# A change to a kernel

A Trainium2 kernel in raw Bass for eight cores. Each change is traced through the code before it is run; then its result is given, and at the end why.

## The inputs

From the reference program:

~~~python
D_MODEL = 1024
BATCH = 16
SEQ = 2048
DEPTH = 1
LRU_WIDTH = D_MODEL
LRU_BLOCKS = 8
LRU_BLOCK_DIM = LRU_WIDTH // LRU_BLOCKS
CONV_WIDTH = 4
LRU_C = 8.0
HG_WIDTH = D_MODEL
HG_EXPAND = 128
HG_HEADS = HG_WIDTH // HG_EXPAND
HG_HEAD_V = HG_WIDTH // HG_HEADS
CHUNK = 64
HG_SCALE = HG_EXPAND ** -0.5
N_BRANCH = 2
EPS = 1e-6
IN_COLS = 2 * LRU_WIDTH + 4 * HG_WIDTH + N_BRANCH * D_MODEL
SPLITS = [LRU_WIDTH, 2 * LRU_WIDTH, 2 * LRU_WIDTH + HG_WIDTH, 2 * LRU_WIDTH + 2 * HG_WIDTH,
          2 * LRU_WIDTH + 3 * HG_WIDTH, 2 * LRU_WIDTH + 4 * HG_WIDTH]
kernel_name = "hybrid_hawk_hgrn2_gated_block"
def setup_inputs(seed: int = 0) -> dict:
    key = jax.random.key(seed)
    ks = jax.random.split(key, 20)
    f32 = jnp.float32
    nrm = lambda k, shape, scale: jax.random.normal(k, shape, f32) * scale
    x = jax.random.normal(ks[0], (BATCH, SEQ, D_MODEL), f32)
    w_in = nrm(ks[1], (DEPTH, D_MODEL, IN_COLS), D_MODEL ** -0.5)
    b_merge = nrm(ks[2], (DEPTH, N_BRANCH * D_MODEL), 0.01)
    conv_w = nrm(ks[3], (DEPTH, CONV_WIDTH, LRU_WIDTH), CONV_WIDTH ** -0.5)
    conv_b = nrm(ks[4], (DEPTH, LRU_WIDTH), 0.01)
    rg_wx = nrm(ks[5], (DEPTH, LRU_BLOCKS, LRU_BLOCK_DIM, LRU_BLOCK_DIM), LRU_BLOCK_DIM ** -0.5)
    rg_bx = nrm(ks[6], (DEPTH, LRU_BLOCKS, LRU_BLOCK_DIM), 0.01)
    rg_wa = nrm(ks[7], (DEPTH, LRU_BLOCKS, LRU_BLOCK_DIM, LRU_BLOCK_DIM), LRU_BLOCK_DIM ** -0.5)
    rg_ba = nrm(ks[8], (DEPTH, LRU_BLOCKS, LRU_BLOCK_DIM), 0.01)
    u = jax.random.uniform(ks[9], (DEPTH, LRU_WIDTH), f32, minval=0.9, maxval=0.999)
    a0 = u ** (1.0 / LRU_C)
    rg_lambda = jnp.log(a0) - jnp.log1p(-a0)
    hg_lb_logits = nrm(ks[10], (DEPTH + 1, HG_WIDTH), 0.1)
    hg_norm_g = 1.0 + nrm(ks[11], (DEPTH, HG_HEAD_V), 0.05)
    proj_a = nrm(ks[12], (DEPTH, LRU_WIDTH, D_MODEL), LRU_WIDTH ** -0.5)
    proj_b = nrm(ks[13], (DEPTH, HG_WIDTH, D_MODEL), HG_WIDTH ** -0.5)
    w_out = nrm(ks[14], (DEPTH, D_MODEL, D_MODEL), D_MODEL ** -0.5)
    norm_g = 1.0 + nrm(ks[15], (DEPTH, D_MODEL), 0.05)
    final_norm_g = 1.0 + nrm(ks[16], (D_MODEL,), 0.05)
    return {"x": x, "w_in": w_in, "b_merge": b_merge, "conv_w": conv_w, "conv_b": conv_b,
            "rg_wx": rg_wx, "rg_bx": rg_bx, "rg_wa": rg_wa, "rg_ba": rg_ba, "rg_lambda": rg_lambda,
            "hg_lb_logits": hg_lb_logits, "hg_norm_g": hg_norm_g, "proj_a": proj_a, "proj_b": proj_b,
            "w_out": w_out, "norm_g": norm_g, "final_norm_g": final_norm_g}
~~~

## The kernel

This version passes the check below. Parts that the changes do not touch are left out, as marked.

~~~python
import numpy as np
import concourse.bass as bass
import concourse.mybir as mybir
from concourse.bass_utils import run_bass_kernel_spmd
F32 = mybir.dt.float32
BF16 = mybir.dt.bfloat16
AF = mybir.ActivationFunctionType
ALU = mybir.AluOpType
D = 1024
SEQ = 2048
NB = 2
TT = 512
NT = SEQ // TT
NTILES = NB * NT
NCH = 8
EPS = 1e-6
LRU_C = 8.0
HG_SCALE = 128.0 ** -0.5
NSLOT = 14
RESIDENT = 8
XLAT = 8000.0
GATES0 = (4, 4, 4, 4)
I1_FIRST = 2
LAST_X = [(NTILES - 1, 2), (NTILES - 1, 3)]
RAWQ = []
RAWF = []
FIRST_GATES = [("gma", 0, e) for e in range(8)] + [("gmb", 0, e) for e in range(8)]
AB = 3000.0
BD0 = 0.43
LOOK = 14
FB = 90000.0
LN_HALF = -0.6931471805599453
P_NG = 0
P_CW = 8
P_CB = 40
P_BX = 48
P_BA = 56
P_LAM = 64
P_L0 = 72
P_L1 = 80
P_HG = 88
P_BM = 89
NPAR = 105
W_IN_COLS = {"xa": 0, "ga": 1024, "q": 2048, "f": 3072, "i": 4096, "gb": 5120, "gma": 6144, "gmb": 7168}
FM = ["xa", "q", "f", "ga", "gb", "gma", "gmb", "pa", "pb"]
TM = ["i", "wo"]
PIECES = [(n, m) for n in FM for m in range(8)] + [(n, e) for n in TM for e in range(8)]
PIDX = {ne: k for k, ne in enumerate(PIECES)}
NP = len(PIECES)
RESIDENT_PIECES = [PIDX["i", e] for e in range(4)] + [PIDX["wo", e] for e in range(RESIDENT - 4)]
PLAN = (3, 3, 0, 4, 2, 4, 3, 1, 4, 2, 3, 4, 3, 4, 2, 3)
STORE = {k: PLAN[n % len(PLAN)] for n, k in enumerate(k for k in range(NP) if k not in RESIDENT_PIECES)}
ENGINES = ("pe", "act", "dve", "pool", "sp")
T_SIG, T_SILU, T_LE = 1, 2, 3
class Buf:
    __slots__ = ("name", "last_w", "readers")
    def __init__(self, name):
        self.name = name
        self.last_w = None
        self.readers = []
class Bank:
    __slots__ = ("name", "last_w", "readers", "users", "left", "phys", "index", "free_at", "pool")
    def __init__(self, pool):
        self.name = "bank"
        self.pool = pool
        self.index = 0
        self.last_w = None
        self.readers = []
        self.users = []
        self.left = 0
        self.phys = None
        self.free_at = 0.0
    @property
    def f32(self):
        return self.phys[:, :]
    @property
    def b16(self):
        return self.phys[:, :].bitcast(BF16)
class Fixed(Buf):
    __slots__ = ("phys",)
    def __init__(self, phys, name):
        Buf.__init__(self, name)
        self.phys = phys
class Op:
    __slots__ = ("eng", "fn", "deps", "order", "succ", "dma_sem", "nbytes", "sig", "need_sig", "cost", "table",
                 "key", "npred", "ready", "end", "seq", "bias", "banks", "chain", "takes", "lat")
    def __init__(self, eng, fn, dma_sem, cost, table, nbytes, bias, seq):
        self.eng = eng
        self.fn = fn
# ... lines 90 to 92 left out
        self.dma_sem = dma_sem
        self.nbytes = nbytes
        self.sig = None
        self.need_sig = False
        self.cost = cost
# ... lines 98 to 108 left out
class Prog:
    HOP = {"pe": 270.0, "act": 220.0, "dve": 180.0, "pool": 150.0, "sp": 100.0}
    OWN = {"pe": 0.0, "act": 200.0, "dve": 180.0, "pool": 150.0, "sp": 0.0}
    DMA_LAT = 2000.0
    DMA_RATE = 308.0
    TABLE = 1300.0
    TABLE_PEN = 9000.0
    TABLE_IDLE = 300.0
    LE_BATCH = 2500.0
    LE_HOLD = 0.0
    def __init__(self, pools):
        self.all = []
        self.pools = pools
        self.ops = {e: [] for e in ENGINES}
        self.chains = {}
    def emit(self, eng, fn, reads=(), writes=(), dma_sem=None, cost=100.0, table=0, nbytes=0, bias=0.0, chain=None, after=(), lat=0.0):
        op = Op(eng, fn, dma_sem, cost, table, nbytes, bias, len(self.all))
        op.lat = lat
        deps = {}
        for b in reads:
            if b.last_w is not None:
                deps[id(b.last_w)] = b.last_w
        for b in writes:
            if b.last_w is not None:
                deps[id(b.last_w)] = b.last_w
            for r in b.readers:
                deps[id(r)] = r
        for d in after:
            deps[id(d)] = d
        for d in deps.values():
            if d.eng == "pe" and eng == "pe":
                op.order.append(d)
            else:
                op.deps.append(d)
                d.need_sig = True
        op.chain = chain
        if chain is not None:
            prev = self.chains.get(chain)
            if prev is not None and id(prev) not in deps:
                op.order.append(prev)
            self.chains[chain] = op
        for b in reads:
            b.readers.append(op)
        for b in writes:
            b.last_w = op
            b.readers = []
        for b in list(reads) + list(writes):
            if isinstance(b, Bank):
                if not b.users:
                    op.takes = b
                b.users.append(op)
                op.banks.append(b)
        if dma_sem is not None:
            op.need_sig = True
        self.all.append(op)
        return op
    def hop(self, a, b):
        if a.dma_sem is not None:
            return 60.0
        if a.eng == b.eng:
            return self.OWN[a.eng]
        return self.HOP[a.eng]
    def arrange(self):
# ... lines 172 to 185 left out
        for p, l in seq.items():
            k = len(self.pools[p])
            for n in range(len(l) - k):
                for u in l[n].users:
                    if u.eng != "pe" and u is not l[n].users[0]:
                        virt[id(u)] = l[n + k].users[0]
        for op in reversed(self.all):
            own = op.cost if op.dma_sem is None else self.DMA_LAT + op.lat + op.nbytes / self.DMA_RATE
            after = 0.0
            for s, lag in op.succ:
# ... lines 196 to 215 left out
        def starts(o):
            if o.takes is not None:
                l = idle[o.takes.pool]
                if not l:
                    return None
                return max(o.ready, min(i[0] for i in l))
            return o.ready
        def pick(e):
# ... lines 224 to 234 left out
            stay = [(v, o) for v, o in c if not o.table or o.table == table]
            move = [(v, o) for v, o in c if o.table and o.table != table]
            if move and table != T_LE and move[0][1].bias < FB:
                first = min(v for v, o in move)
                if sum(o.cost for v, o in move if v <= max(first, now) + 100.0) < self.LE_BATCH:
# ... lines 240 to 247 left out
            if s0 is None:
                return t1, s1
            if t0 <= t1 + self.TABLE_IDLE and not (s1.key < s0.key - self.TABLE_PEN and t1 <= t0):
                return t0, s0
            return t1, s1
        while left:
            best = None
            for e in ENGINES:
                got = pick(e)
                if got is not None and (best is None or got[0] < best[0]):
                    best = (got[0], e, got[1])
            t, e, op = best
# ... lines 260 to 274 left out
            start = t
            if op.table and op.table != table:
                start += self.TABLE
                table = op.table
            free[e] = start + op.cost
            if op.dma_sem is not None:
                took = op.nbytes / self.DMA_RATE
                now = start + op.cost
                dma_free = max(dma_free, now) + took
                if e == "sp":
                    sp_free = max(sp_free, now) + min(2 * took, dma_free - now)
                    op.end = min(sp_free, dma_free) + self.DMA_LAT + op.lat
# ... lines 287 to 304 left out
    def finalize(self, nc, block, engine_sems, out_ops):
# ... lines 306 to 323 left out
        def run(e, engobj):
            waited = {}
            for op in self.ops[e]:
# ... lines 327 to 337 left out
                if op.sig is not None:
                    ins.then_inc(op.sig[0], op.sig[2])
            if e == "sp":
                for sem, val in finals.values():
                    engobj.wait_ge(sem, val)
        @block.tensor
        def _(eng):
            run("pe", eng)
        @block.scalar
        def _(eng):
            run("act", eng)
        @block.vector
        def _(eng):
            run("dve", eng)
        @block.gpsimd
        def _(eng):
            run("pool", eng)
        @block.sync
        def _(eng):
            run("sp", eng)
class Ring:
    def __init__(self, tiles, name):
        self.tiles = tiles
        self.bufs = [Buf("%s%d" % (name, i)) for i in range(len(tiles))]
        self.n = 0
    def take(self):
        i = self.n % len(self.tiles)
        self.n += 1
        return self.tiles[i], self.bufs[i], i
def build_nc():
    nc = bass.Bass("TRN2", target_bir_lowering=False)
    dram = {}
    dram["x"] = nc.dram_tensor("x", [NB * SEQ, D], F32, kind="ExternalInput").ap()
    dram["xt"] = nc.dram_tensor("xt", [NTILES, 128, NCH, TT], F32, kind="ExternalInput").ap()
    dram["wpk"] = nc.dram_tensor("wpk", [NP, 128, 1024], F32, kind="ExternalInput").ap()
    dram["rg_wx"] = nc.dram_tensor("rg_wx", [128, 8, 128], F32, kind="ExternalInput").ap()
    dram["rg_wa"] = nc.dram_tensor("rg_wa", [128, 8, 128], F32, kind="ExternalInput").ap()
    dram["params"] = nc.dram_tensor("params", [128, NPAR], F32, kind="ExternalInput").ap()
    dram["fng"] = nc.dram_tensor("fng", [128, D], F32, kind="ExternalInput").ap()
    dram["consts"] = nc.dram_tensor("consts", [128, 256], F32, kind="ExternalInput").ap()
    dram["y"] = nc.dram_tensor("y", [NB * SEQ, D], F32, kind="ExternalOutput").ap()
    dram["wbf"] = nc.dram_tensor("wbf", [NP, 128, 1024], BF16, kind="Internal").ap()
    _build(nc, dram)
    return nc
def _build(nc, dram):
    from contextlib import ExitStack
    with ExitStack() as es:
        def sb(name, shape, dt):
            return es.enter_context(nc.sbuf_tensor(name, shape, dt))
        def sem(name):
            return es.enter_context(nc.semaphore(name))
        def ring(name, n, shape, dt):
            return Ring([sb("%s%d" % (name, i), shape, dt) for i in range(n)], name)
        PS = [es.enter_context(nc.psum_tensor("PS%d" % i, [128, 512], F32)) for i in range(8)]
        WS = [sb("WS%d" % i, [128, 1024], BF16) for i in range(NSLOT)]
        WR = [sb("WR%d" % i, [128, 1024], BF16) for i in range(RESIDENT)]
        P = Prog({"d": PS[0:4], "b": PS[4:5], "s": PS[5:8], "w": WS})
        engine_sems = {e: sem("s_" + e) for e in ENGINES}
        PAR = sb("PAR", [128, NPAR], F32)
        DP = sb("DP", [128, 88], F32)
        FNG = sb("FNG", [128, D], F32)
        IDB = sb("IDB", [128, 128], BF16)
        IDF = sb("IDF", [128, 128], F32)
        ONF = sb("ONF", [128, 128], F32)
        KEEP = sb("KEEP", [128, TT], BF16)
        NHALF = sb("NHALF", [128, 4], F32)
        EPSC = sb("EPSC", [128, 1], F32)
        MSK = sb("MSK", [128, 128], BF16)
        SMALL = sb("SMALL", [128, 48], F32)
        G3 = sb("G3", [128, 8, 4], F32)
        BREF = sb("BREF", [128, 8, 9], F32)
        HST = sb("HST", [128, 8], F32)
        HALO = sb("HALO", [128, 8, 3], F32)
        TST = sb("TST", [128, 8, 128], F32)
        WX = sb("WXb", [128, 8, 128], BF16)
        WA = sb("WAb", [128, 8, 128], BF16)
        RB = sb("RB", [128, TT], F32)
        HT = [sb("HT%d" % i, [128, NCH, TT], BF16) for i in range(2)]
        SG = sb("SG", [128, 8, TT], BF16)
        GA = sb("GA", [128, 8, TT], BF16)
        GB = sb("GB", [128, 8, TT], BF16)
        SGB = [sb("SGB%d" % i, [128, 8, TT], BF16) for i in range(2)]
        VV = sb("VV", [128, 4, D], BF16)
# ... lines 421 to 439 left out
        r_EP = ring("EP", 3, [128, TT], BF16)
        def bl(name, n):
            return [Buf("%s%d" % (name, i)) for i in range(n)]
        b_PAR, b_DP, b_FNG = Buf("PAR"), Buf("DP"), Buf("FNG")
        b_IDB, b_RB, b_WX, b_WA = Buf("IDB"), Buf("RB"), Buf("WX"), Buf("WA")
        b_EPSC, b_ONF, b_NH, b_IDF, b_MSK, b_KEEP = bl("K", 6)
        b_HT = [bl("HT%d_" % i, NCH) for i in range(2)]
        b_SG, b_GA, b_GB = bl("SG", 8), bl("GA", 8), bl("GB", 8)
        b_SGB = [bl("SGB%d_" % i, 8) for i in range(2)]
        b_VV = [bl("VV%d_" % n, 2) for n in range(4)]
        b_HST, b_HALO = bl("HST", 8), bl("HALO", 8)
        b_TST, b_G3, b_BREF = bl("TST", 8), bl("G3", 8), bl("BREF", 8)
        b_SMX, b_SMF, b_SMH, b_SML = Buf("SMX"), bl("SMF", 4), bl("SMH", 4), [bl("SML%d" % i, 2) for i in range(2)]
        s_c = [sem("ld_c%d" % i) for i in range(5)]
        s_ws = [[sem("ws%d_%d" % (q, i)) for i in range(NSLOT)] for q in range(3)]
        s_wr = [sem("wr%d" % i) for i in range(RESIDENT)]
        s_xf = [sem("xf%d" % i) for i in range(4)]
        s_xr = [sem("ld_x%d" % i) for i in range(4)]
        s_st = [sem("st_y%d" % i) for i in range(4)]
        s_ht = [sem("ld_h%d" % i) for i in range(2)]
        s_xl = [sem("ld_xl%d" % i) for i in range(2)]
        s_last = [sem("st_l%d" % i) for i in range(4)]
        out_ops = []
        par = lambda col: PAR[:, col:col + 1]
        dp = lambda col: DP[:, col:col + 1]
        def act(fn, reads, writes, cost, table=0, bias=0.0):
            return P.emit("act", fn, reads, writes, cost=cost, table=table, bias=bias, chain="tab" if table and bias < FB else None)
        def dve(fn, reads, writes, cost, bias=0.0):
            return P.emit("dve", fn, reads, writes, cost=cost, bias=bias)
        def pool(fn, reads, writes, cost, bias=0.0):
            return P.emit("pool", fn, reads, writes, cost=cost, bias=bias)
        CST = TST[:, 0:2, :].rearrange("p a b -> p (a b)")
        b_cst = b_TST[0:2]
        xv = dram["x"].rearrange("(n j p) d -> n j p d", j=4, p=128)
        yv = dram["y"].rearrange("(n j p) d -> n j p d", j=4, p=128)
        XF = []
        FIRST = []
        def rsqrt_small(c0, w, n, bs, bias=0.0):
            pool(lambda e: e.tensor_scalar(SMALL[:, c0:c0 + w], SMALL[:, c0:c0 + w], 1.0 / n, EPS, ALU.mult, ALU.add), [bs], [bs], 300.0, bias=bias)
            pool(lambda e: e.tensor_tensor(SMALL[:, c0:c0 + w], SMALL[:, c0:c0 + w], NHALF[:, 0:w], ALU.pow), [bs, b_NH], [bs], 160.0 + 220.0 * w, bias=bias)
            return SMALL[:, c0:c0 + w]
        def x_load(tile, j, after=()):
            T, b, i = r_XR.take()
            P.emit("sp", lambda e: e.dma_start(out=T[:, :], in_=xv[tile, j]), writes=[b], dma_sem=s_xr[i], cost=450.0, nbytes=1 << 19, after=after, lat=XLAT if tile < 4 else 2000.0)
            return T, b, i
        def ht_load(tile):
            p = tile % 2
            after = [P.chains["dense"]] if "dense" in P.chains else ()
            P.emit("pool", lambda e: e.dma_start(out=HT[p][:, :, :], in_=dram["xt"][tile]), writes=b_HT[p], dma_sem=s_ht[p],
                   cost=560.0, nbytes=1 << 21, after=after)
        def ht_first():
            F = [GA[:, :, :].rearrange("p c t -> p (c t)").bitcast(F32), GB[:, :, :].rearrange("p c t -> p (c t)").bitcast(F32)]
            T4 = []
            for g in range(4):
                T, b = F[g // 2][:, (g % 2) * D:(g % 2 + 1) * D], (b_GA, b_GB)[g // 2][4 * (g % 2):4 * (g % 2) + 4]
                T4.append((T, b))
                XF.append(P.emit("sp", lambda e, g=g, T=T: e.dma_start(out=T.rearrange("p (c t) -> p c t", c=2), in_=dram["xt"][0, :, 2 * g:2 * g + 2, :]),
                                 writes=b, dma_sem=s_xf[g], cost=450.0, nbytes=1 << 19, bias=FB))
            ps = Bank("b")
            def ones(S, bS, g):
                P.emit("pe", lambda e: e.matmul(ps.f32, ONF[:, :], S[:, :], start=(g == 0), stop=(g == 4)), [bS, b_ONF], [ps],
                       cost=1100.0, bias=FB, chain="rb")
            for g in range(4):
# ... lines 503 to 514 left out
            for c in range(NCH):
                T, b = T4[c // 2]
                act(lambda e, c=c, T=T: e.activation(HT[1][:, c, :], T[:, (c % 2) * TT:(c % 2 + 1) * TT], AF.Copy, scale=par(P_NG + c)), b + [b_PAR], [b_HT[1][c]], 590.0)
            for c in range(NCH):
                T, b = T4[c // 2]
                dve(lambda e, c=c, T=T: e.scalar_tensor_tensor(HT[0][:, c, :], T[:, (c % 2) * TT:(c % 2 + 1) * TT], par(P_NG + c), RB[:, :], ALU.mult, ALU.mult),
                    b + [b_RB, b_PAR], [b_HT[0][c]], 670.0)
        def ht_make(tile):
            after = [P.chains["dense"]] if tile == 1 else ()
# ... lines 524 to 529 left out
            for j in range(4):
                G, bg, _ = r_DG.take()
                dve(lambda e, G=G, j=j: e.tensor_scalar(G[:, :], IDF[:, :], rs[:, j:j + 1], None, ALU.mult), [b_IDF, b_SMX], [bg], 210.0)
                P.emit("pe", lambda e, G=G, j=j: e.matmul(pt.f32[:, j * 128:(j + 1) * 128], ONF[:, :], G[:, :], start=True, stop=True),
                       [bg, b_ONF], [pt], cost=230.0, chain="rb")
            act(lambda e: e.activation(RB[:, :], pt.f32, AF.Copy), [pt], [b_RB], 490.0)
            H, bH = HT[tile % 2], b_HT[tile % 2]
            for c in range(NCH):
                dve(lambda e, c=c: e.scalar_tensor_tensor(H[:, c, :], H[:, c, :], par(P_NG + c), RB[:, :], ALU.mult, ALU.mult),
                    [bH[c], b_RB, b_PAR], [bH[c]], 670.0)
        b_WBF = bl("WBF", NP)
        nload = {}
        groups = []
        kept = {}
        def load_piece(name, e_, tile):
# ... lines 545 to 549 left out
            if k in RESIDENT_PIECES:
                i = len(kept)
                W = Fixed(WR[i], "WR%d" % i)
                kept[k] = W
                P.emit("pool", lambda e: e.dma_start(out=W.phys[:, :], in_=dram["wpk"][k]), [], [W], dma_sem=s_wr[i], cost=560.0, nbytes=1 << 19,
                       after=hold, chain="load")
                return W
            W = Bank("w")
            st = STORE[k]
            if tile > st:
                P.emit("sp", lambda e: e.dma_start(out=W.phys[:, :], in_=dram["wbf"][k]), [b_WBF[k]], [W], dma_sem=s_ws[0], cost=450.0, nbytes=290000, chain="load")
            else:
                P.emit("pool", lambda e: e.dma_start(out=W.phys[:, :], in_=dram["wpk"][k]), [], [W], dma_sem=s_ws[1], cost=560.0, nbytes=1 << 19,
                       after=hold, chain="load")
                if tile == st:
                    P.emit("sp", lambda e: e.dma_start(out=dram["wbf"][k], in_=W.phys[:, :]), [W], [b_WBF[k]], dma_sem=s_ws[2], cost=450.0, nbytes=290000)
            return W
        def group_fm(name, m, tile, src, src_bufs):
            W = load_piece(name, m, tile)
            ps = Bank("d")
            for k in range(8):
                P.emit("pe", lambda e, k=k: e.matmul(ps.f32, W.phys[:, k * 128:(k + 1) * 128], src(k), start=(k == 0), stop=(k == 7)),
                       [W] + src_bufs(k), [ps], cost=217.0, chain="dense")
            groups.append(P.chains["dense"])
            return ps
        def group_tm(W, src, src_bufs):
            ps = Bank("d")
            for k in range(8):
                P.emit("pe", lambda e, V=W[k // 2], k=k: e.matmul(ps.f32, src(k), V.phys[:, (k % 2) * 512:(k % 2 + 1) * 512], start=(k == 0), stop=(k == 7)),
                       [W[k // 2]] + src_bufs(k), [ps], cost=217.0, chain="dense")
            groups.append(P.chains["dense"])
            return ps
        def hsrc(tile):
            p = tile % 2
            return (lambda k: HT[p][:, k, :]), (lambda k: [b_HT[p][k]])
        live = {}
        def xa_group(tile, m):
            it = tile % NT
            raw = tile == 0 and m < 2
            ps = group_fm("xa", m, tile, *hsrc(1 if raw else tile))
            X, bX, _ = r_XA.take()
            C, bC, _ = r_XC.take()
            if it == 0:
                pool(lambda e: e.memset(X[:, 0:3], 0.0), [], [bX], 180.0)
            else:
                pool(lambda e: e.tensor_copy(X[:, 0:3], HALO[:, m, :]), [b_HALO[m]], [bX], 500.0)
            if raw:
                dve(lambda e: e.tensor_tensor(X[:, 3:3 + TT], ps.f32, RB[:, :], ALU.mult), [ps, b_RB], [bX], 690.0)
            else:
                act(lambda e: e.activation(X[:, 3:3 + TT], ps.f32, AF.Copy), [ps], [bX], 490.0)
            if it < NT - 1:
                pool(lambda e: e.tensor_copy(HALO[:, m, :], X[:, TT:TT + 3]), [bX], [b_HALO[m]], 500.0)
            dve(lambda e: e.tensor_scalar(C[:, :], X[:, 0:TT], par(P_CW + m), par(P_CB + m), ALU.mult, ALU.add), [bX, b_PAR], [bC], 440.0)
            for k in range(1, 4):
                dve(lambda e, k=k: e.scalar_tensor_tensor(C[:, :], X[:, k:k + TT], par(P_CW + 8 * k + m), C[:, :], ALU.mult, ALU.add),
                    [bX, bC, b_PAR], [bC], 690.0)
            live["xc", tile, m] = (C, bC)
        def bd_unit(tile, m):
            X, bX = live["xc", tile, m]
            C, bC, _ = r_XCB.take()
            dve(lambda e: e.tensor_copy(C[:, :], X[:, :]), [bX], [bC], 335.0)
            I, bI, _ = r_GI.take()
            A, bA, _ = r_AA.take()
            ps = Bank("b")
            P.emit("pe", lambda e, ps=ps: e.matmul(ps.f32, WX[:, m, :], C[:, :], start=True, stop=True), [b_WX, bC], [ps], cost=217.0, chain="rb")
            act(lambda e, ps=ps: e.activation(I[:, :], ps.f32, AF.Tanh, bias=dp(72 + m), scale=0.5), [ps, b_DP], [bI], 590.0, T_SILU)
            ps = Bank("b")
            P.emit("pe", lambda e, ps=ps: e.matmul(ps.f32, WA[:, m, :], C[:, :], start=True, stop=True), [b_WA, bC], [ps], cost=217.0, chain="rb")
            act(lambda e, ps=ps: e.activation(A[:, :], ps.f32, AF.Tanh, bias=dp(80 + m), scale=0.5), [ps, b_DP], [bA], 590.0, T_SILU)
            dve(lambda e: e.scalar_tensor_tensor(X[:, :], I[:, :], 1.0, X[:, :], ALU.add, ALU.mult), [bX, bI], [bX], 615.0)
            live["aa", tile, m] = (A, bA)
        def lru_unit(tile, m):
            it = tile % NT
            X, bX = live.pop(("xc", tile, m))
            A, bA = live.pop(("aa", tile, m))
            M, bM, _ = r_MM.take()
# ... lines 626 to 628 left out
            act(lambda e: e.activation(M[:, :], M[:, :], AF.Exp, scale=0.5, bias=LN_HALF), [bM], [bM], 530.0, T_LE)
            dve(lambda e: e.tensor_tensor(X[:, :], X[:, :], M[:, :], ALU.mult), [bX, bM], [bX], 615.0)
            if it == 0:
                dve(lambda e: e.tensor_tensor_scan(M[:, :], A[:, :], X[:, :], 0.0, ALU.mult, ALU.add), [bA, bX], [bM], 1200.0)
            else:
                dve(lambda e: e.tensor_tensor_scan(M[:, :], A[:, :], X[:, :], HST[:, m:m + 1], ALU.mult, ALU.add), [bA, bX, b_HST[m]], [bM], 1200.0)
            if it < NT - 1:
                pool(lambda e: e.tensor_copy(HST[:, m:m + 1], M[:, TT - 1:TT]), [bM], [b_HST[m]], 500.0)
            live["mm", tile, m] = (M, bM)
        def ya_unit(tile, m):
            M, bM = live.pop(("mm", tile, m))
            dve(lambda e: e.tensor_tensor(SG[:, m, :], M[:, :], SG[:, m, :], ALU.mult), [bM, b_SG[m]], [b_SG[m]], 615.0)
        def q_group(tile, m):
            ps = group_fm("q", m, tile, *hsrc(tile))
            Q, bQ, _ = r_QT.take()
            if (tile, m) in RAWQ:
                B, bB, _ = live["bb", tile, m] = r_BB.take()
                dve(lambda e: e.tensor_copy(B[:, :], ps.f32), [ps], [bB], 615.0)
                act(lambda e: e.activation(Q[:, :], B[:, :], AF.Silu), [bB], [bQ], 490.0, T_SILU)
            else:
                act(lambda e: e.activation(Q[:, :], ps.f32, AF.Silu), [ps], [bQ], 490.0, T_SILU)
            live["q", tile, m] = (Q, bQ)
        def f_group(tile, m):
            ps = group_fm("f", m, tile, *hsrc(tile))
            S, bS, _ = r_SS.take()
            if (tile, m) in RAWF:
                dve(lambda e: e.tensor_copy(S[:, :], ps.f32), [ps], [bS], 615.0)
                act(lambda e: e.activation(S[:, :], S[:, :], AF.Tanh, scale=-0.5), [bS], [bS], 490.0, T_SILU)
            else:
                act(lambda e: e.activation(S[:, :], ps.f32, AF.Tanh, scale=-0.5), [ps], [bS], 490.0, T_SILU)
            live["s", tile, m] = (S, bS)
        def decay_unit(tile, m):
            S, bS = live["s", tile, m]
            B, bB, _ = live.pop(("bb", tile, m), None) or r_BB.take()
            act(lambda e: e.activation(B[:, :], S[:, :], AF.Ln, bias=dp(8 + m), scale=dp(40 + m)), [bS, b_DP], [bB], 700.0, T_LE)
            dve(lambda e: e.tensor_tensor_scan(B[:, :], KEEP[:, :], B[:, :], 0.0, ALU.mult, ALU.add), [bB, b_KEEP], [bB], 1130.0)
            dve(lambda e: e.tensor_copy(BREF[:, m, 1:9], B[:, 63::64]), [bB], [b_BREF[m]], 100.0)
            B4 = B[:, :].rearrange("p (n t) -> p n t", n=4)
            dve(lambda e: e.tensor_tensor(B4[:, :, 0:64], B4[:, :, 0:64], BREF[:, m, 1:9:2].unsqueeze(2).to_broadcast([128, 4, 64]), ALU.subtract),
                [bB, b_BREF[m]], [bB], 350.0)
            dve(lambda e: e.tensor_tensor(G3[:, m, :], BREF[:, m, 0:8:2], BREF[:, m, 1:9:2], ALU.add), [b_BREF[m]], [b_G3[m]], 100.0)
            pool(lambda e: e.tensor_copy(BREF[:, m, 0:1], BREF[:, m, 8:9]), [b_BREF[m]], [b_BREF[m]], 500.0)
            live["b", tile, m] = (B, bB)
# ... lines 672 to 684 left out
        def i_load(tile, h):
            live["wi", tile, h] = [load_piece("i", h * 4 + g, tile) for g in range(4)]
        def i_group(tile, h, j):
            p = tile % 2
            if j == 0:
                i_load(tile, h)
            ps = group_tm(live["wi", tile, h], lambda k: HT[p][:, k, j * 128:(j + 1) * 128], lambda k: [b_HT[p][k]])
            dve(lambda e: e.tensor_copy(VV[:, j, h * 512:(h + 1) * 512], ps.f32), [ps], [b_VV[j][h]], 615.0)
        def ga_group(tile, m):
            ps = group_fm("ga", m, tile, *hsrc(tile))
            act(lambda e: e.activation(SG[:, m, :], ps.f32, AF.Silu), [ps], [b_SG[m]], 490.0, T_SILU)
        def gb_group(tile, m):
            ps = group_fm("gb", m, tile, *hsrc(tile))
            z = tile % 2
            act(lambda e: e.activation(SGB[z][:, m, :], ps.f32, AF.Silu), [ps], [b_SGB[z][m]], 490.0, T_SILU)
        def gm_group(name, tile, m):
            ps = group_fm(name, m, tile, *hsrc(tile))
            G, bG, c = (GA, b_GA, 56) if name == "gma" else (GB, b_GB, 64)
            act(lambda e: e.activation(G[:, m, :], ps.f32, AF.Tanh, bias=dp(c + m), scale=0.5), [ps, b_DP], [bG[m]], 590.0, T_SILU)
        def ape(fn, reads, writes):
            P.emit("pe", fn, reads, writes, cost=56.0, bias=AB, chain="attn")
        CS = [slice(n * 128, (n + 1) * 128) for n in range(4)]
        def att_a(tile, m):
# ... lines 708 to 710 left out
            L, bL, _ = r_KTT.take()
            T, bT, _ = r_ATT.take()
            for n in range(4):
                ape(lambda e, n=n: e.transpose(p1.b16[:, CS[n]], K[:, CS[n]], IDB[:, :]), [bK, b_IDB], [p1])
            act(lambda e: e.activation(L[:, :, :].rearrange("p h d -> p (h d)"), p1.b16[:, 0:512], AF.Copy), [p1], [bL], 490.0, bias=AB)
            for n in range(4):
                ape(lambda e, n=n: e.matmul(pa.f32[:, CS[n]], K[:, CS[n]], Q[:, CS[n]], start=True, stop=True), [bK, bQ], [pa])
            dve(lambda e: e.tensor_tensor(T[:, :, :], pa.f32.rearrange("p (h t) -> p h t", h=4),
                                          MSK[:, :].unsqueeze(1).to_broadcast([128, 4, 128]), ALU.mult), [pa, b_MSK], [bT], 615.0, bias=AB)
            live["a", tile, m] = (L, bL, T, bT)
        def att_b(tile, m):
            it = tile % NT
            L, bL, T, bT = live.pop(("a", tile, m))
            Q, bQ = live.pop(("q", tile, m))
            live.pop(("k", tile, m))
            po, pk = Bank("s"), Bank("s")
            S, bS, _ = r_ST.take()
            SB, bSB, _ = r_SBF.take()
            h = m // 4
            vcol = slice(m * 128, (m + 1) * 128)
            last = it == NT - 1
            n_kv = 3 if last else 4
            for n in range(n_kv):
                ape(lambda e, n=n: e.matmul(pk.f32[:, CS[n]], L[:, n, :], VV[:, n, vcol], start=True, stop=True), [bL, b_VV[n][h]], [pk])
            inter = [n for n in range(4) if not (it == 0 and n == 0)]
            cur, bcur = TST[:, m, :], b_TST[m]
            for n in range(4):
                if n in inter:
                    act(lambda e, n=n, cur=cur: e.activation(SB[:, n, :], cur, AF.Copy, scale=G3[:, m, n:n + 1]), [bcur, b_G3[m]], [bSB], 292.0, bias=AB)
                if n < n_kv:
                    dst, bdst = (S[:, n, :], bS) if n < 3 else (TST[:, m, :], b_TST[m])
                    if n in inter:
                        dve(lambda e, n=n, cur=cur, dst=dst: e.scalar_tensor_tensor(dst, cur, G3[:, m, n:n + 1], pk.f32[:, CS[n]], ALU.mult, ALU.add),
                            [pk, bcur, b_G3[m]], [bdst], 290.0, bias=AB)
                    else:
                        dve(lambda e, n=n, dst=dst: e.tensor_copy(dst, pk.f32[:, CS[n]]), [pk], [bdst], 200.0, bias=AB)
                    cur, bcur = dst, bdst
            for n in range(4):
                ape(lambda e, n=n: e.matmul(po.f32[:, CS[n]], T[:, n, :], VV[:, n, vcol], start=True, stop=n not in inter), [bT, b_VV[n][h]], [po])
                if n in inter:
                    ape(lambda e, n=n: e.matmul(po.f32[:, CS[n]], Q[:, CS[n]], SB[:, n, :], start=False, stop=True), [bQ, bSB], [po])
            c0 = 16 + 4 * (m % 4)
            bs = b_SMH[m % 4]
            J, bJ, _ = r_JNK.take()
            act(lambda e: e.activation(J[:, :], po.f32, AF.Square), [po], [bJ], 520.0, bias=AB)
            dve(lambda e: e.tensor_reduce(SMALL[:, c0:c0 + 4], J[:, :].rearrange("p (h v) -> p h v", h=4), mybir.AxisListType.X, ALU.add), [bJ], [bs], 600.0, bias=AB)
            rs = rsqrt_small(c0, 4, 128, bs, AB)
            O, bO, _ = r_ONB.take()
            dve(lambda e: e.tensor_tensor(O[:, :, :], po.f32.rearrange("p (h v) -> p h v", h=4), rs.unsqueeze(2).to_broadcast([128, 4, 128]), ALU.mult),
                [po, bs], [bO], 615.0, bias=AB)
            live["o", tile, m] = (O, bO)
        def att_c(tile, m):
            O, bO = live.pop(("o", tile, m))
            z = tile % 2
            p2 = Bank("s")
            for n in range(4):
                ape(lambda e, n=n: e.transpose(p2.b16[:, CS[n]], O[:, n, :], IDB[:, :]), [bO, b_IDB], [p2])
            dve(lambda e: e.scalar_tensor_tensor(SGB[z][:, m, :], p2.b16[:, 0:512], par(P_HG), SGB[z][:, m, :], ALU.mult, ALU.mult),
                [p2, b_PAR, b_SGB[z][m]], [b_SGB[z][m]], 670.0, bias=AB)
        def pa_group(tile, m):
            ps = group_fm("pa", m, tile, lambda k: SG[:, k, :], lambda k: [b_SG[k]])
            dve(lambda e: e.scalar_tensor_tensor(GA[:, m, :], GA[:, m, :], 1.0, ps.f32, ALU.add, ALU.mult), [ps, b_GA[m]], [b_GA[m]], 615.0)
        def pb_group(tile, m):
            z = tile % 2
            ps = group_fm("pb", m, tile, lambda k: SGB[z][:, k, :], lambda k: [b_SGB[z][k]])
            dve(lambda e: e.scalar_tensor_tensor(GB[:, m, :], GB[:, m, :], 1.0, ps.f32, ALU.add, ALU.mult), [ps, b_GB[m]], [b_GB[m]], 615.0)
            dve(lambda e: e.tensor_tensor(GB[:, m, :], GB[:, m, :], GA[:, m, :], ALU.add), [b_GB[m], b_GA[m]], [b_GB[m]], 335.0)
        def wo_load(tile, h):
            live["wo", tile, h] = [load_piece("wo", h * 4 + g, tile) for g in range(4)]
        def wo_group(tile, j, h):
            if j == 0:
                wo_load(tile, h)
            if h == 0:
                live["x", tile, j] = x_load(tile, j) if (tile, j) not in LAST_X else x_last(tile, j)
            X, bX, i = live["x", tile, j]
            sl = slice(h * 512, h * 512 + 512)
            ps = group_tm(live["wo", tile, h], lambda k: GB[:, k, j * 128:(j + 1) * 128], lambda k: [b_GB[k]])
            dve(lambda e: e.scalar_tensor_tensor(X[:, sl], ps.f32, 0.5, X[:, sl], ALU.mult, ALU.add), [ps, bX], [bX], 615.0)
            if tile == NTILES - 1 and j > 1:
                c0 = 40 + 2 * (j - 2) + h
                bm = b_SML[j - 2]
                Q, bq, _ = r_JNK.take()
                act(lambda e: e.activation(Q[:, :], X[:, sl], AF.Square, scale=D ** -0.5, accum_out=SMALL[:, c0:c0 + 1]), [bX], [bq, bm[h]], 530.0)
                if h == 0:
                    pool(lambda e: e.tensor_scalar(SMALL[:, c0:c0 + 1], SMALL[:, c0:c0 + 1], EPS, None, ALU.add), [bm[0]], [bm[0]], 300.0)
                bY = live["y", j, h] = Buf("Y%d" % h)
                dve(lambda e: e.tensor_tensor(X[:, sl], X[:, sl], FNG[:, sl], ALU.mult), [bX, b_FNG], [bX, bY], 615.0)
                if h == 1:
                    r, r0 = SMALL[:, c0:c0 + 1], SMALL[:, c0 - 1:c0]
                    pool(lambda e: e.tensor_scalar(r, r, r0, None, ALU.add), bm, bm[1:], 300.0)
                    pool(lambda e: e.tensor_tensor(r, r, NHALF[:, 0:1], ALU.pow), bm[1:] + [b_NH], bm[1:], 280.0)
                    for g in range(2):
                        sg, bg = slice(512 * g, 512 * g + 512), live["y", j, g]
                        if j == 3 and g == 0:
                            dve(lambda e, sg=sg: e.tensor_scalar(X[:, sg], X[:, sg], r, None, ALU.mult), [bg, bm[1]], [bg], 455.0)
                        else:
                            act(lambda e, sg=sg: e.activation(X[:, sg], X[:, sg], AF.Copy, scale=r), [bg, bm[1]], [bg], 500.0)
                        out_ops.append(P.emit("sp", lambda e, sg=sg: e.dma_start(out=yv[tile, j, :, sg], in_=X[:, sg]), [bg], [], dma_sem=s_last[2 * (j - 2) + g], cost=450.0, nbytes=1 << 18))
            elif h == 1:
                Q, bq, _ = r_SQJ.take()
                act(lambda e: e.activation(Q[:, :], X[:, :], AF.Square, accum_out=SMALL[:, 40 + j:41 + j]), [bX], [bq, b_SMF[j]], 1240.0)
                rs = rsqrt_small(40 + j, 1, D, b_SMF[j])
                dve(lambda e: e.scalar_tensor_tensor(X[:, :], X[:, :], rs, FNG[:, :], ALU.mult, ALU.mult), [bX, b_SMF[j], b_FNG], [bX], 1200.0)
                out_ops.append(P.emit("sp", lambda e: e.dma_start(out=yv[tile, j], in_=X[:, :]), [bX], [], dma_sem=s_st[i], cost=450.0, nbytes=1 << 19))
        def x_last(tile, j):
            p = (tile + 1) % 2
            g = LAST_X.index((tile, j))
            T = HT[p][:, 4 * g:4 * g + 4, :].rearrange("p c t -> p (c t)").bitcast(F32)
            b = Buf("XL%d" % g)
            P.emit("sp", lambda e: e.dma_start(out=T, in_=xv[tile, j]), writes=b_HT[p][4 * g:4 * g + 4] + [b], dma_sem=s_xl[g], cost=450.0, nbytes=1 << 19)
            return T, b, 0
        def setup():
            P.emit("sp", lambda e: e.dma_start(out=PAR[:, :], in_=dram["params"]), writes=[b_PAR], dma_sem=s_c[0], cost=450.0, nbytes=60000, bias=99000.0)
            dve(lambda e: e.memset(EPSC[:, :], EPS), [], [b_EPSC], 60.0, FB)
            act(lambda e: e.activation(SMALL[:, 47:48], EPSC[:, :], AF.Exp), [b_EPSC], [Buf("warm")], 200.0, T_LE, FB)
            d = [b_DP]
            dv = lambda fn, r: P.emit("dve", fn, r + d, d, cost=170.0, bias=FB)
            al = lambda fn, r: P.emit("act", fn, r + d, d, cost=210.0, table=T_LE, bias=FB)
            al(lambda e: e.activation(DP[:, 32:40], PAR[:, P_LAM:P_LAM + 8], AF.Exp, scale=-1.0), [b_PAR])
            al(lambda e: e.activation(DP[:, 40:48], DP[:, 32:40], AF.Ln, bias=1.0), [])
            dv(lambda e: e.tensor_tensor(DP[:, 16:24], PAR[:, P_L1:P_L1 + 8], PAR[:, P_L0:P_L0 + 8], ALU.subtract), [b_PAR])
            al(lambda e: e.activation(DP[:, 16:24], DP[:, 16:24], AF.Exp), [])
            dv(lambda e: e.tensor_scalar(DP[:, 16:24], DP[:, 16:24], 1.0, None, ALU.add), [])
            dv(lambda e: e.reciprocal(DP[:, 8:16], DP[:, 16:24]), [])
            dv(lambda e: e.tensor_scalar(DP[:, 16:24], DP[:, 8:16], -0.5, 0.5, ALU.mult, ALU.add), [])
            al(lambda e: e.activation(DP[:, 24:32], DP[:, 16:24], AF.Ln, scale=HG_SCALE), [])
            dve(lambda e: e.memset(ONF[:, :], 1.0), [], [b_ONF], 100.0)
            dve(lambda e: e.memset(NHALF[:, :], -0.5), [], [b_NH], 100.0)
        def setup_late():
            d = [b_DP]
            dv = lambda fn, r: P.emit("dve", fn, r + d, d, cost=170.0, after=FIRST)
            dv(lambda e: e.tensor_tensor(DP[:, 8:16], DP[:, 8:16], DP[:, 16:24], ALU.add), [])
            dv(lambda e: e.tensor_scalar(DP[:, 0:8], DP[:, 40:48], -LRU_C, None, ALU.mult), [])
            dv(lambda e: e.tensor_scalar(DP[:, 48:56], DP[:, 40:48], -0.5 * LRU_C, None, ALU.mult), [])
            dv(lambda e: e.tensor_scalar(DP[:, 40:48], DP[:, 16:24], -1.0, None, ALU.mult), [])
            dv(lambda e: e.tensor_scalar(DP[:, 56:72], PAR[:, P_BM:P_BM + 16], 0.5, None, ALU.mult), [b_PAR])
            dv(lambda e: e.tensor_scalar(DP[:, 72:88], PAR[:, P_BX:P_BX + 16], 0.5, None, ALU.mult), [b_PAR])
        def setup_consts():
            hold = [P.chains["dense"]]
            P.emit("sp", lambda e: e.dma_start(out=CST, in_=dram["consts"]), writes=b_cst, dma_sem=s_c[2], cost=450.0, nbytes=130000, after=hold, lat=6000.0)
            P.emit("pool", lambda e: e.dma_start(out=WX[:, :, :], in_=dram["rg_wx"]), writes=[b_WX], dma_sem=s_c[3], cost=560.0, nbytes=1 << 19, chain="load")
            P.emit("pool", lambda e: e.dma_start(out=WA[:, :, :], in_=dram["rg_wa"]), writes=[b_WA], dma_sem=s_c[4], cost=560.0, nbytes=1 << 19, chain="load")
            dve(lambda e: e.tensor_copy(IDB[:, :], CST[:, 0:128]), b_cst, [b_IDB], 230.0)
            dve(lambda e: e.tensor_copy(IDF[:, :], CST[:, 0:128]), b_cst, [b_IDF], 230.0)
            dve(lambda e: e.tensor_copy(MSK[:, :], CST[:, 128:256]), b_cst, [b_MSK], 230.0)
            pool(lambda e: e.memset(KEEP[:, :], 1.0), [], [b_KEEP], 600.0)
            pool(lambda e: e.memset(KEEP[:, 0::64], 0.0), [], [b_KEEP], 100.0)
            pool(lambda e: e.memset(BREF[:, :, 0:1], 0.0), [], b_BREF, 100.0)
        AB = 20000.0
        setup()
        ev = []
        def at(time, fn, *args):
            ev.append((time, len(ev), fn, args))
        def pair(c):
            return [(c // 4, 2 * (c % 4) + e) for e in range(2)] if 0 <= c < 4 * NTILES else []
        at(-3.5, ht_first)
        at(-0.31, setup_late)
        at(0.17, setup_consts)
        at(1.2, lambda: P.emit("sp", lambda e: e.dma_start(out=FNG[:, :], in_=dram["fng"]), writes=[b_FNG], dma_sem=s_c[1], cost=450.0, nbytes=1 << 19,
                                after=[P.chains["dense"]]))
        for t in range(1, NTILES):
            at(4 * t - 2.4, ht_load, t)
            at(4 * t - 2.2, ht_make, t)
        for c in range(-1, 4 * NTILES + 4):
            t, ph = c // 4, c % 4
            cur, prev, nxt = pair(c), pair(c - 1), pair(c + 1)
            S, N = [], []
            for a in cur:
                S += [(q_group,) + a, (f_group,) + a]
            final = 4 * NTILES - 1
            gated = prev if c < final else prev + cur if c == final else []
            S += [(ga_group,) + a for a in gated]
            S += [(gb_group,) + a for a in gated]
            name, tt = ("gmb", t - 1) if ph < 2 else ("gma", t)
            if t == 0 and c >= 0:
                S += [(gm_group,) + g for g in FIRST_GATES[sum(GATES0[:c]):sum(GATES0[:c + 1])]]
            elif c in (4, 5):
                S += [(gm_group,) + g for g in FIRST_GATES[sum(GATES0):][(c - 4) * 4:(c - 3) * 4]]
            elif 0 <= tt < NTILES - 1 and (name, tt) != ("gmb", 0) or tt == NTILES - 1 and name == "gma":
                S += [(gm_group, name, tt, 4 * (ph % 2) + e) for e in range(4)]
            elif tt == NTILES - 1 and ph == 0:
                S += [(gm_group, name, tt, e) for e in range(8)]
            N += [(xa_group,) + a for a in nxt]
            before, here, after = 0 <= t - 1, 0 <= t < NTILES, t + 1 < NTILES
            if ph == 0 and before:
                N += [(pa_group, t - 1, e) for e in range(8)]
            if ph == 1 and here:
                N += [(i_group, t, 1, e) for e in range(4 if t else I1_FIRST)]
            if c == 2:
                N += [(i_group, 0, 1, e) for e in range(I1_FIRST, 4)]
            if ph == 1 and before:
                N += [(pb_group, t - 1, e) for e in range(4)]
            early = 0 if t == NTILES - 1 else 4
            if ph == 2 and before:
                N += [(pb_group, t - 1, e) for e in range(4, 8)] + [(wo_group, t - 1, e // 2, e % 2) for e in range(early)]
            if ph == 3 and before:
                N = [(wo_group, t - 1, e // 2, e % 2) for e in range(early, 8)] + N
            if ph == 3 and here and after or c == 0:
                N += [(i_group, t + (ph == 3), 0, e) for e in range(4)]
            for n, g in enumerate(S):
# ... lines 911 to 928 left out
def _consts():
    c = np.zeros((128, 256), np.float32)
    c[:, 0:128] = np.eye(128, dtype=np.float32)
    s = np.arange(128)[:, None]
    t = np.arange(128)[None, :]
    c[:, 128:256] = (s <= t).astype(np.float32)
    return c
def _pack_params(inp):
    def fm(v, n):
        return np.ascontiguousarray(np.asarray(v, np.float32).reshape(n, 128).T)
# ... lines 939 to 951 left out
def _pack_weights(inp):
# ... lines 953 to 956 left out
    for n, (name, e) in enumerate(PIECES):
        W = extra[name] if name in extra else w_in[:, W_IN_COLS[name]:W_IN_COLS[name] + 1024]
# ... lines 959 to 964 left out
def make_in_maps(inp, n_cores=8):
# ... lines 966 to 975 left out
    for c in range(n_cores):
        m = dict(shared)
        xc = x[NB * c:NB * (c + 1)].reshape(NB * SEQ, D)
        m["x"] = np.ascontiguousarray(xc)
        m["xt"] = np.ascontiguousarray(xc.reshape(NTILES, TT, NCH, 128).transpose(0, 3, 2, 1))
        maps.append(m)
    return maps
def kernel(**inputs):
    nc = build_nc()
    in_maps = make_in_maps(inputs)
    res = run_bass_kernel_spmd(nc, in_maps, core_ids=list(range(8)))
    out = np.concatenate([np.asarray(r["y"]).reshape(NB, SEQ, D) for r in res.results], axis=0)
    return out.astype(np.float32)
~~~

## The check

Each version is built for the chip and then run in the instruction-level simulator with its race detector on. The run must end, and the outputs must be finite and agree with the reference within bounds. A version can fail by a data race, a semaphore race, a deadlock, NaN or inf, wrong values, a read of memory that it has not written, or a refusal by the build. The simulator fills memory that was never written with NaN and refuses most reads of bytes that still belong to an earlier tile. The race detector takes semaphore waits and drains, with what follows from them, as order. Queue order serves between TensorE's matmuls and transposes, except in the row-tile case below; on another engine it does not order a compute instruction's write after an earlier compute instruction's read, whatever the distance. It also counts as data races, when nothing orders them, two engines on one PSUM bank and 32-partition quadrant, reads included; two matmuls from different row tiles of one tiling mode into one bank and quadrant; and two Pool instructions in which different Q7 cores both read or both write the same 16 partitions, the cores being counted from each operand's start partition. A wait on an engine's compute instruction covers its earlier compute instructions. Most reads of SBUF or PSUM bytes last written under another tensor's name are refused, padding included.

## Change 1, to the kernel above

~~~diff
--- before.py
+++ after.py
@@ -783,24 +783,24 @@
             if h == 0:
                 live["x", tile, j] = x_load(tile, j) if (tile, j) not in LAST_X else x_last(tile, j)
             X, bX, i = live["x", tile, j]
+            bX = bX[h] if (tile, j) in LAST_X else bX
             sl = slice(h * 512, h * 512 + 512)
             ps = group_tm(live["wo", tile, h], lambda k: GB[:, k, j * 128:(j + 1) * 128], lambda k: [b_GB[k]])
             dve(lambda e: e.scalar_tensor_tensor(X[:, sl], ps.f32, 0.5, X[:, sl], ALU.mult, ALU.add), [ps, bX], [bX], 615.0)
-            if tile == NTILES - 1 and j > 1:
-                c0 = 40 + 2 * (j - 2) + h
+            if (tile, j) in LAST_X:
+                c0 = 32 + 2 * (j - 2) + h
                 bm = b_SML[j - 2]
                 Q, bq, _ = r_JNK.take()
                 act(lambda e: e.activation(Q[:, :], X[:, sl], AF.Square, scale=D ** -0.5, accum_out=SMALL[:, c0:c0 + 1]), [bX], [bq, bm[h]], 530.0)
                 if h == 0:
                     pool(lambda e: e.tensor_scalar(SMALL[:, c0:c0 + 1], SMALL[:, c0:c0 + 1], EPS, None, ALU.add), [bm[0]], [bm[0]], 300.0)
-                bY = live["y", j, h] = Buf("Y%d" % h)
-                dve(lambda e: e.tensor_tensor(X[:, sl], X[:, sl], FNG[:, sl], ALU.mult), [bX, b_FNG], [bX, bY], 615.0)
+                dve(lambda e: e.tensor_tensor(X[:, sl], X[:, sl], FNG[:, sl], ALU.mult), [bX, b_FNG], [bX], 615.0)
                 if h == 1:
                     r, r0 = SMALL[:, c0:c0 + 1], SMALL[:, c0 - 1:c0]
                     pool(lambda e: e.tensor_scalar(r, r, r0, None, ALU.add), bm, bm[1:], 300.0)
                     pool(lambda e: e.tensor_tensor(r, r, NHALF[:, 0:1], ALU.pow), bm[1:] + [b_NH], bm[1:], 280.0)
                     for g in range(2):
-                        sg, bg = slice(512 * g, 512 * g + 512), live["y", j, g]
+                        sg, bg = slice(512 * g, 512 * g + 512), live["x", tile, j][1][g]
                         if j == 3 and g == 0:
                             dve(lambda e, sg=sg: e.tensor_scalar(X[:, sg], X[:, sg], r, None, ALU.mult), [bg, bm[1]], [bg], 455.0)
                         else:
@@ -816,8 +816,8 @@
             p = (tile + 1) % 2
             g = LAST_X.index((tile, j))
             T = HT[p][:, 4 * g:4 * g + 4, :].rearrange("p c t -> p (c t)").bitcast(F32)
-            b = Buf("XL%d" % g)
-            P.emit("sp", lambda e: e.dma_start(out=T, in_=xv[tile, j]), writes=b_HT[p][4 * g:4 * g + 4] + [b], dma_sem=s_xl[g], cost=450.0, nbytes=1 << 19)
+            b = bl("XL%d_" % g, 2)
+            P.emit("sp", lambda e: e.dma_start(out=T, in_=xv[tile, j]), writes=b_HT[p][4 * g:4 * g + 4] + b, dma_sem=s_xl[g], cost=450.0, nbytes=1 << 19)
             return T, b, 0
         def setup():
             P.emit("sp", lambda e: e.dma_start(out=PAR[:, :], in_=dram["params"]), writes=[b_PAR], dma_sem=s_c[0], cost=450.0, nbytes=60000, bias=99000.0)
~~~

### Trace

1. The diff, hunk by hunk.
   - `bX = bX[h] if (tile, j) in LAST_X else bX`: picks a per-half Buf for tile 7, j = 2 and 3.
   - The branch test becomes `(tile, j) in LAST_X`.
   - `c0 = 32 + 2 * (j - 2) + h`: statistic columns of SMALL move from 40..43 to 32..35.
   - `bY` and `live["y", j, h]` are removed; the FNG multiply writes `[bX]` only.
   - The final loop takes `bg` from `live["x", tile, j][1][g]`.
   - `x_last` returns `b = bl("XL%d_" % g, 2)`, and its DMA writes `b_HT[p][4g..4g+3] + b`.
   - No semaphore, PSUM bank or tensor shape changes.

2. Python types and indices. `wo_group` unpacks `X, bX, i = live["x", tile, j]`. For (7,2) and (7,3) the tuple is `(T, b, 0)` with b a list of two Bufs, and `bX[h]` takes 0 or 1. For every other (tile, j), `x_load` returns a single Buf and the conditional leaves it alone. The rebinding is local, so h = 1 unpacks the list again. `bl` is defined in `_build` before `x_last`, and `b_HT[p][...] + b` is list plus list. In the loop, `live["x", tile, j][1]` is that list. The `elif h == 1` branch receives a plain `bX` only if the two conditions agree: LAST_X is `[(7, 2), (7, 3)]` and the old test was tile 7, j > 1. They are the same set.

3. Is the load ordered before both halves? The DMA is `last_w` of both Bufs, because `for b in writes: b.last_w = op`. With j = 2, h = 0 the DVE `scalar_tensor_tensor` reads `[ps, bX]`, giving a dependency on the DMA through `b[0]`. With h = 1, `b[1].last_w` is still the DMA, so that instruction gets its own dependency, where formerly it had one through the half-0 chain. `emit` puts both in `op.deps`, since neither side is TensorE. `s_xl[g]` is used by one DMA for each g. The Trainium skill's DMA page says that only the full 16 shows the data has landed; the wait lines of `run` are left out, but the dependency itself is recorded and is of the kind used for every other load.

4. Does the load overwrite HT bytes still in use? p = (7+1)%2 = 0. HT[0] last held tile 6; `ht_load` for tile 7 uses p = 1 and no later tile exists. The writes still include `b_HT[0][0:4]` for g = 0 and `[4:8]` for g = 1, so every recorded reader becomes a dependency. Bytes: four chunks of 512 bf16 are 4096 bytes per partition, which is 1024 fp32. The two g ranges are disjoint.

5. Splitting the Buf removes orderings between half 0 and half 1. Which accesses were held only by them? For j = 2:
   - h=0: DVE writes X[0:512]; ACT Square reads X[0:512]; DVE FNG multiply writes X[0:512].
   - h=1: the same on X[512:1024].
   
   Each instruction uses `X[:, sl]` with `sl = slice(h*512, h*512+512)`, so no byte is shared across the halves. The removed link is DVE h=1 waiting for ACT Square h=0 and for the h=0 multiply. No PSUM operand is freed by it, as `ps` has its own Bank and its reader is still listed. FNG is only read.

6. Within one half: Square reads `bX` and is appended to readers. The multiply then lists `bX` as a write, so it depends on both the Square and the earlier DVE write. The Trainium skill's VectorE page warns that DVE queue order does not make a same-engine read-after-write safe; here the DVE-to-DVE dependency goes to `op.deps`, because only a pe-pe pair takes the `op.order` path. So it is a signalled wait.

7. The final scaling, formerly on `bY`. For g = 0 in j = 2, ACT reads `[bg, bm[1]]` and writes `[bg]` with bg = `b[0]`; its `last_w` is the h=0 multiply. For g = 1, `b[1].last_w` is the h=1 multiply, emitted just above. For j = 3, g = 0, the DVE `tensor_scalar` gets the same dependency on a DVE instruction. Could the write pass the Square's read of the same half? The multiply waits for the Square and the scaling waits for the multiply, so the order follows. The store DMA reads `[bg]`, whose `last_w` is the scaling. Nothing writes those HT bytes later. Lambdas bind `sg=sg`; X, r and c0 are fixed within the call.

8. The column move. For j = 2: h=0 gives c0 = 32, h=1 gives 33, with `r0` = column 32. For j = 3: 34 and 35, r0 = 34. SMALL is 48 wide, so all lie inside. Who else uses 32..35? SMH covers 16 + 4*(m%4) .. +3, i.e. 16..31. SMF covers 40..43, the warm-up uses 47. The columns of SMX are in omitted lines of `ht_make`. Suppose they were 32..35: the last `ht_make` (tile 7) reads them through `rs[:, j:j+1]` on DVE, then ones-matmul, RB, HT[1], tile 7's projections, and finally the `wo` matmul whose `ps` precedes the Square. Each link is a dependency, so even that overlap would be ordered. The move also ends the sharing of 40 and 41 with `b_SMF[0]` and `b_SMF[1]`, which had different Buf names.

9. Is column 32 read before it is written? Square writes it through `accum_out`, then Pool reads it under `bm[0]` and writes it. If accum_out added to old contents, the first use of 40..43 in earlier tiles would be on unwritten bytes also, and later ones would add stale statistics to each new row; the earlier-tile formula `rsqrt_small(40 + j, 1, D, ...)` is consistent only with an overwrite. Column 33: Square writes `bm[1]`, Pool's add reads `bm` (both), then `pow` reads and writes `bm[1]`.

10. Arithmetic: Square with scale D**-0.5 sums to half of the mean square; adding EPS to half 0, then half 1, then pow -0.5 gives the rsqrt of mean + EPS. The later FNG multiply comes after the Square in each half, so the statistic is of unweighted X. This is unaltered.

11. Scheduling. Fewer dependencies can reorder ready instructions in `arrange` (partly omitted), but every edge still goes from an earlier emission to a later one, so no cycle is added. `r_JNK` slots remain guarded by `bq`. `live["y", ...]` has no other printed user.

12. Weighing. No fault was met. The riskiest new access is the half-1 DVE add, which may now run beside the ACT Square of half 0; the disjoint `X[:, sl]` slices and the DMA being `last_w` of both Bufs close it. The forecast is that the version passes, with the omitted lines as the remaining doubt.

Verdict before the run: it passes the check (chance of passing: 94 in 100).

### Result

The version passed the check. It also gave the right result on a Trainium2 chip.

## Why change 1 passed

A near version failed with a data race:

~~~text
RaceCondition: Single-core race (core 0)
WRITE(SMALL) without proper synchronization with prior op READ(SMALL) which is DVE instruction #1922, but this WRITE is only synchronized with DVE instructions through #1920.
Prior Instruction I-15755 : DVE TensorScalarPtr out=[dt.float32@XR0_set:[[1024, 128], [1, 1024]]] in=[dt.float32@XR0_set:[[1024, 128], [1, 1024]], dt.float32@SMALL_set+41:[[48, 128], [1, 1]], dt.float32@FNG_set:[[1024, 128], [1, 1024]]] op0=AluOpType.mult reverse0=False op1=AluOpType.mult reverse1=False apply_transpose=False is_tensor_scalar_addr=False is_scalar_tensor_tensor=True is_tensor_tensor_scan=False negate_second_output=False  update:S[s_dve]++1
[cut]
~~~

From that version to this one:

~~~diff
--- before.py
+++ after.py
@@ -789,5 +789,5 @@
             dve(lambda e: e.scalar_tensor_tensor(X[:, sl], ps.f32, 0.5, X[:, sl], ALU.mult, ALU.add), [ps, bX], [bX], 615.0)
             if (tile, j) in LAST_X:
-                c0 = 40 + 2 * (j - 2) + h
+                c0 = 32 + 2 * (j - 2) + h
                 bm = b_SML[j - 2]
                 Q, bq, _ = r_JNK.take()
~~~

The edit drops an order. With one Buf per row, the half-1 DVE add of row j = 2 had to wait for the half-0 Square and FNG multiply. `bX = bX[h] if (tile, j) in LAST_X else bX` removes that wait, so the half-1 add and its Square may come earlier.

The danger lies in SMALL, not in X. With `c0 = 40 + 2 * (j - 2) + h`, j = 2, h = 1 writes column 41 under `b_SML[0][1]`. The j = 1 path reads the same column under `b_SMF[1]`, in the multiply by `rs` and FNG. `emit` links accesses through shared Buf or Bank objects, `after` or `chain`, and none of these links these two directly.

The message names that reader: DVE #1922, `XR0` with `SMALL_set+41` and `FNG_set`. The write was synchronized with DVE only through #1920. The write's instruction is not printed; it is likely the ACT Square, waiting on the half-1 add.

In the kernel before the change the same columns overlapped. The longer half-0 chain likely put the half-1 add behind the j = 1 multiply in the DVE queue, and a wait on an engine's compute instruction covers its earlier compute instructions. If so, that protection came from the schedule, not from a dependency.

`c0 = 32 + 2 * (j - 2) + h` gives 32..35, clear of the 40..43 of `b_SMF`. The deciding rule comes from the code, and the message confirms it.

The trace in hindsight. Step 8 decided it, but only in passing: it saw that the move "ends the sharing of 40 and 41 with `b_SMF[0]` and `b_SMF[1]`", and did not follow this to the j = 1 read that the split had left unprotected. The old columns 42 and 43 also met `b_SMF[2]` and `b_SMF[3]` of earlier tiles.

Step 5 asked what the removed links alone had held, and looked only at X, FNG and PSUM. Step 12 therefore named the half-1 add on X as the riskiest access, and did not weigh the column move.

Step 10's "half of the mean square" is loose: each Square gives the share of its own 512 columns in the mean square, and the two shares need not be equal. The columns of SMX in step 8 rest on left-out lines, as do the waits of step 3 and the schedule of step 11; step 9's overwrite is inferred. The result shows that none of these is a fault in this version.

To carry over. When a dependency object is split so that two halves may run apart, list every other memory those instructions touch, such as statistic columns, and check whether the same bytes are also tracked under a different Buf that the removed order had been covering.
